# A change to a kernel

A Trainium2 kernel in raw Bass. Each change is traced through the code before it is run; then its result is given, and at the end why.

## The inputs

From the reference program:

~~~python
D_MODEL = 1024
BATCH = 1
SEQ = 512
DEPTH = 2
D_MIX = D_MODEL
SSD_WIDTH = D_MIX // 2
SSD_HEADDIM = 64
SSD_HEADS = SSD_WIDTH // SSD_HEADDIM
SSD_GROUPS = 2
SSD_HEADS_PER_GROUP = SSD_HEADS // SSD_GROUPS
SSD_STATE = 128
SSD_XBC = SSD_WIDTH + 2 * SSD_GROUPS * SSD_STATE
CONV_WIDTH = 4
CHUNK = 128
ATTN_WIDTH = D_MIX - SSD_WIDTH
DIFF_HEAD_DIM = 64
DIFF_HEADS = ATTN_WIDTH // (2 * DIFF_HEAD_DIM)
DIFF_V_DIM = 2 * DIFF_HEAD_DIM
ATTN_QK = DIFF_HEADS * 2 * DIFF_HEAD_DIM
ATTN_V = DIFF_HEADS * DIFF_V_DIM
Q_BLOCK = 128
ROPE_THETA = 10000.0
D_FF = -(-(8 * D_MODEL) // (3 * 256)) * 256
IN_SPLITS = (SSD_WIDTH, SSD_XBC, SSD_HEADS, ATTN_QK, ATTN_QK, ATTN_V)
D_IN_PROJ = SSD_WIDTH + SSD_XBC + SSD_HEADS + 2 * ATTN_QK + ATTN_V
ALPHA = (2 * DEPTH) ** 0.25
BETA = (8 * DEPTH) ** -0.25
N_MOD = 6
EPS = 1e-5
kernel_name = 'hymba_ssd_diffattn_deepnorm_adaln'
_drawn_inputs = setup_inputs
def setup_inputs(seed: int = 0) -> dict:
    key = jax.random.key(seed)
    ks = jax.random.split(key, 22)
    f32 = jnp.float32
    L = DEPTH
    def nrm(k, shape, scale):
        return jax.random.normal(k, shape, f32) * scale
    x = nrm(ks[0], (BATCH, SEQ, D_MODEL), 1.0)
    c = nrm(ks[1], (BATCH, D_MODEL), 1.0)
    w_mod = nrm(ks[2], (L, D_MODEL, N_MOD * D_MODEL), 0.01)
    b_mod = nrm(ks[3], (L, N_MOD * D_MODEL), 0.01)
    w_in = nrm(ks[4], (L, D_MODEL, D_IN_PROJ), D_MODEL ** -0.5)
    conv_w = nrm(ks[5], (L, CONV_WIDTH, SSD_XBC), CONV_WIDTH ** -0.5)
    conv_b = nrm(ks[6], (L, SSD_XBC), 0.02)
    dt0 = jnp.exp(jax.random.uniform(ks[7], (L, SSD_HEADS), f32, math.log(1e-3), math.log(1e-1)))
    dt_bias = dt0 + jnp.log(-jnp.expm1(-dt0))
    a_log = jnp.log(jax.random.uniform(ks[8], (L, SSD_HEADS), f32, 1.0, 16.0))
    d_skip = 1.0 + nrm(ks[9], (L, SSD_HEADS), 0.02)
    ssd_norm_w = 1.0 + nrm(ks[10], (L, SSD_WIDTH), 0.02)
    lam_qk = nrm(ks[11], (L, 4, DIFF_HEAD_DIM), 0.1)
    attn_norm_w = 1.0 + nrm(ks[12], (L, DIFF_V_DIM), 0.02)
    w_out = nrm(ks[13], (L, D_MIX, D_MODEL), BETA * D_MIX ** -0.5)
    ln1_g = 1.0 + nrm(ks[14], (L, D_MODEL), 0.02)
    ln1_b = nrm(ks[15], (L, D_MODEL), 0.02)
    w_gate_up = nrm(ks[16], (L, D_MODEL, 2 * D_FF), D_MODEL ** -0.5)
    w_down = nrm(ks[17], (L, D_FF, D_MODEL), BETA * D_FF ** -0.5)
    ln2_g = 1.0 + nrm(ks[18], (L, D_MODEL), 0.02)
    ln2_b = nrm(ks[19], (L, D_MODEL), 0.02)
    return {'x': x, 'c': c, 'w_mod': w_mod, 'b_mod': b_mod, 'w_in': w_in,
            'conv_w': conv_w, 'conv_b': conv_b, 'dt_bias': dt_bias, 'a_log': a_log,
            'd_skip': d_skip, 'ssd_norm_w': ssd_norm_w, 'lam_qk': lam_qk,
            'attn_norm_w': attn_norm_w, 'w_out': w_out, 'ln1_g': ln1_g, 'ln1_b': ln1_b,
            'w_gate_up': w_gate_up, 'w_down': w_down, 'ln2_g': ln2_g, 'ln2_b': ln2_b}
def setup_inputs(seed=0):
    import zlib
    import numpy as np
    out = dict(_drawn_inputs(seed))
    spreads = {}
    factors = {'b_mod': 3.553, 'conv_b': 5.262, 'd_skip': 8.0, 'ssd_norm_w': 8.0, 'attn_norm_w': 8.0}
    for name, (base, spread) in spreads.items():
        noise = np.random.default_rng([zlib.crc32(name.encode()), seed]).standard_normal(out[name].shape)
        drawn = base * np.exp(spread * noise) if base else spread * noise
        out[name] = __import__('jax').numpy.asarray(drawn.astype(out[name].dtype))
    for name, factor in factors.items():
        out[name] = (out[name] * factor).astype(out[name].dtype)
    return out
~~~

## The kernel

This version passes the check below. Parts that the changes do not touch are left out, as marked.

~~~python
import math
from contextlib import ExitStack
import numpy as np
import concourse.bass as bass
from concourse import mybir
F32 = mybir.dt.float32
F32R = mybir.dt.float32r
BF16 = mybir.dt.bfloat16
ALU = mybir.AluOpType
ACT = mybir.ActivationFunctionType
AXX = mybir.AxisListType.X
P = 128
LAYERS = 2
D = 1024
SEQ = 512
CH = SEQ // P
KD = D // P
HEADS = 8
HDIM = 64
AH = 4
D_FF = 2816
FT = D_FF // P
EPS = 1e-5
# ... lines 24 to 30 left out
MLP_G = FT // 2
U_MLP = 32
U_OUT = 24
U_DOWN = U_MLP + 4 * MLP_G
DOWN_SLABS = FT // 2
# ... lines 36 to 38 left out
MOD_A = [2] * 4 + [1] * 8 + [0] * 17 + [2, 2, 4]
MOD_DOWN = 12
C_BMOD, C_LN1G, C_LN1B, C_LN2G, C_LN2B = 0, 48, 56, 64, 72
C_CONVW, C_CONVB, C_ATTNW, C_DTB, C_ALOG, C_DSKIP = 80, 112, 120, 121, 129, 137
# ... lines 43 to 51 left out
def raw_of(l, u):
    if u >= UNITS:
        return raw_of(l + 1, u - UNITS)
    if l == 0:
# ... lines 56 to 59 left out
        at = front + sum(MOD_A) + U_MLP
# ... lines 61 to 68 left out
def group_of(u):
    if u < U_OUT:
        return u // 4, u % 4, 4
    if u < U_MLP:
        return G_OUT + (u - U_OUT) // 2, (u - U_OUT) % 2, 2
    if u < U_DOWN:
        return G_MLP + (u - U_MLP) // 4, u % 4, 4
    return NG - 2 + (u - U_DOWN) // DOWN_SLABS, (u - U_DOWN) % DOWN_SLABS, DOWN_SLABS
STEP_COUNT = AH * CH + 2
AHEAD_OF_OUT = 9
FIRST_STEP_AT = 39
Z_PAIR = U_OUT - 2
BETWEEN = {17: [("dt", 0)]}
# ... lines 82 to 98 stand in the diff
        base = nc.sbuf_base
        base += -base % 32
        used = [0]
        def place(name, shape, dt, at=None):
            size = int(np.prod(shape[1:])) * (2 if dt == BF16 else 4)
            off = used[0] if at is None else at
            if at is None:
                used[0] += size + (-size) % 32
            return nc.alloc_sbuf_tensor_at(name, shape, dt, offset=base + off)
        KB = 1024
        xr = place("residual", [P, KD, SEQ], F32)
# ... lines 110 to 123 left out
        yt = place("y_tok", [P, CH, SEQ], F32, F0 + 40 * KB)
# ... lines 125 to 138 left out
        ssdw_row = place("ssdw_row", [P, SEQ], F32, F0 + 84 * KB)
# ... lines 140 to 169 left out
        expa = place("expa", [P, LAYERS, HEADS], F32)
        lam = place("lam", [P, LAYERS, 4], F32)
# ... lines 172 to 177 stand in the diff
        assert base + used[0] <= nc.sbuf_usable_end, (used[0], nc.sbuf_usable_end - base)
        ps = ctx.enter_context(nc.psum_tensor("ps", [P, 8, SEQ], F32))
        def sem(name):
            return ctx.enter_context(nc.semaphore(name))
# ... lines 182 to 187 left out
        ssdw_loaded = sem("ssdw_loaded")
# ... lines 189 to 240 left out
        gated = sem("gated")
        gate_sq = sem("gate_sq")
# ... lines 243 to 248 stand in the diff
        qk_done = sem("qk_done")
        nb_ready = sem("nb_ready")
# ... lines 251 to 281 left out
        def wait_loaded(eng, r, it=0, step=0):
            eng.wait_ge(raw_loaded[r % RING], 16 * (r // RING + 1) + (16 * step // RING) * it)
# ... lines 284 to 297 left out
        def _(sp):
# ... lines 299 to 309 left out
            def room(r, it=0, step=0):
                if r >= RING:
                    sp.wait_ge(slab_split, r - RING + 1 + step * it)
# ... lines 313 to 329 left out
            for l in range(LAYERS):
# ... lines 331 to 335 left out
                for u in range(U_MLP):
# ... lines 337 to 340 left out
                    if u == 24:
                        sp.wait_ge(rope_done, 8 * (l + 1))
                        sp.dma_start(ssdw_row[:, :], ssdw[l]).then_inc(ssdw_loaded, 16)
# ... lines 344 to 359 left out
        def _(pe):
            def slab(l, u, act_hi, act_lo, ready, weights_move=False, bank_free=None, it=0, slabs=1):
                g, j, n = group_of(u)
                step = raw_step(l)
                k0 = 4 if g in (G_OUT + 2, G_OUT + 3) else 0
                pe.wait_ge(slab_split, raw_of(l, u + slabs - 1) + 1 + step * it)
# ... lines 366 to 397 left out
            def mod_reduce(i, it=0):
# ... lines 399 to 405 left out
                for j in range(4):
                    last = pe.matmul(ps[:, mod_bank(i), j:j + 1], macc[:, j * P:(j + 1) * P], ones[:, 0:1],
                                     start=True, stop=True)
                last.then_inc(mod_mm, 1)
            def dt_project(l):
                pe.wait_ge(wdt_ready, l + 1)
                for k in range(KD):
                    for i, (w, a) in enumerate([(wdt_hi, h_hi), (wdt_lo, h_hi), (wdt_hi, h_lo)]):
                        last = pe.matmul(ps[0:HEADS, 7, :], w[:, k, :], a[:, k, :], start=(k == 0 and i == 0),
                                         stop=(k == KD - 1 and i == 2))
                last.then_inc(dt_mm, 1)
            def dt_turn(l, _):
                pe.wait_ge(dt_copied, l + 1)
                for c in range(CH):
                    last = pe.transpose(ps[:, 7, c * HEADS:(c + 1) * HEADS], dtF[0:HEADS, c * P:(c + 1) * P],
                                        ident[0:HEADS, 0:HEADS])
                last.then_inc(dt_turned, 1)
# ... lines 423 to 426 left out
            def ssd_first(l, c):
# ... lines 428 to 440 left out
                for b in range(2):
# ... lines 442 to 444 left out
                    for e in range(4):
                        col = c * HEADS + 4 * b + e
                        last = pe.matmul(bank[:, e, :], dts[:, DAA, col:col + 1].to_broadcast([P, P]), tri,
                                         start=False, stop=(e == 3), skip_group_check=True)
                last.then_inc(ssd_p1, 1)
            def ssd_second(l, c):
# ... lines 451 to 456 left out
                if c > 0:
                    for g in range(2):
                        gd = slice(g * 256, (g + 1) * 256)
                        pe.matmul(ps[:, 5, gd], bcF[:, 2 + g, tok], state[:, gd], start=True, stop=True)
                pe.wait_ge(tok_copied, CH * l + c + 1)
                for g in range(2):
                    gd = slice(g * 256, (g + 1) * 256)
                    last = pe.matmul(ps[:, 6, gd], b_tok[:, c, g * P:(g + 1) * P], xdec[:, gd], start=True, stop=True)
                last.then_inc(ssd_p2, 1)
            def qk(l, t):
                i, h = divmod(t, AH)
                if t < AH:
                    pe.wait_ge(rope_done, 8 * l + AH + h + 1)
                    pe.wait_ge(kpad_ready, AH * l + h + 1)
                if t == 0:
                    pe.wait_ge(ssd_d2, CH * (l + 1))
                else:
                    pe.wait_ge(exp_done, 16 * l + t)
                n = (i + 1) * P
                for m in range(2):
                    pe.matmul(ps[:, 4 + m, 0:n], q[:, h, i * P:(i + 1) * P], kpad[:, m, h, 0:n], start=True, stop=False,
                              skip_group_check=True)
                    last = pe.matmul(ps[:, 4 + m, i * P:n], maskb[:, :], identb[:, :], start=False, stop=True,
                                     skip_group_check=True)
                last.then_inc(qk_done, 1)
            def turn_w(l, t):
# ... lines 483 to 488 left out
                for j in range(t // AH + 1):
                    last = pe.transpose(ps[:, 6, j * P:(j + 1) * P], prob[:, t % 2, 0, j * P:(j + 1) * P], ident)
                last.then_inc(wt_mm, 1)
            def pv(l, t):
# ... lines 493 to 499 left out
                for j in range(i + 1):
                    last = pe.matmul(ps[:, 7, h * P:(h + 1) * P], wT[:, t % 2, j, :], v[:, j, h * P:(h + 1) * P],
                                     start=(j == 0), stop=(j == i))
                last.then_inc(pv_done, 1)
            def turn_o(l, i):
                pe.wait_ge(o_scaled, CH * l + i + 1)
                pe.wait_ge(wt_ready, 16 * l + min(4 * i + 5, 16))
                for h in range(AH):
                    last = pe.transpose(ps[:, 6, h * P:(h + 1) * P], o_tok[:, h * P:(h + 1) * P], ident)
                last.then_inc(tro_mm, 1)
            def step_a(l, t):
                if t < 16:
                    qk(l, t)
                if 1 <= t <= 16:
                    turn_w(l, t - 1)
            def step_b(l, t):
                if t >= 5 and t % 4 == 1:
                    turn_o(l, (t - 5) // 4)
                if 1 <= t <= 16:
                    pv(l, t - 1)
# ... lines 520 to 525 stand in the diff
            def ln_sums(n):
                for i, (src, done) in enumerate(((s1, ln_s1), (s2, ln_s2))):
                    pe.wait_ge(done, (KD - 1) * (n + 1))
                    for c in range(CH):
                        last = pe.matmul(ps[:, 4, 4 * i + c:4 * i + c + 1], src[:, c * P:(c + 1) * P], meancol[:, :],
                                         start=True, stop=True)
                last.then_inc(ln_stats, 1)
            def ln_spread(n):
                for i in range(2):
                    pe.wait_ge(ln_diag, 2 * n + i + 1)
                    pe.matmul(ps[:, 5 + i, :], ones, diag[:, i, :, :], start=True, stop=True).then_inc(ln_rows, 1)
# ... lines 537 to 543 stand in the diff
            for l in range(LAYERS):
                def h_tile(k, e=2 * l):
# ... lines 546 to 562 left out
                }
                for u in range(U_MLP):
# ... lines 565 to 572 stand in the diff
                        step_b(l, STEP_COUNT - 1)
                    if l == 0:
# ... lines 575 to 577 left out
                    if u - 1 in (Z_PAIR, U_OUT + 4, U_OUT + 6):
                        continue
                    if u < U_OUT:
# ... lines 581 to 618 left out
        def _(act):
            chained = [0]
            def chain(ins):
                chained[0] += 1
                ins.then_inc(act_chain, 1)
                act.wait_ge(act_chain, chained[0])
            def hi(l, u, it=0):
                if UNITS * l + u >= LAYERS * UNITS:
                    return
                s = UNITS * l + u
                r = raw_of(l, u)
                wait_loaded(act, r, it, raw_step(l))
                wait_used(act, s - RING, it)
                act.activation(w_hi[:, s % RING, :, :], raw[:, r % RING, :, :], ACT.Copy).then_inc(hi_ready, 1)
            def affine(e, k):
# ... lines 634 to 643 left out
                act.activation(h32[:, k % 2, :], xr[:, k, :], ACT.Identity, bias=vecs[:, VB, k:k + 1],
                               scale=vecs[:, VG, k:k + 1]).then_inc(h32_ready, 1)
                act.wait_ge(h32_ready, 8 * e + k + 1)
                act.activation(h_hi[:, k, :], h32[:, k % 2, :], ACT.Copy).then_inc(h_hi_ready, 1)
            def conv_evac(l, t):
# ... lines 649 to 653 left out
                act.activation(dst, ps[:, t % 4, :], ACT.Identity, bias=prm[:, l, C_CONVB + t:C_CONVB + t + 1],
                               scale=prm[:, l, C_CONVW + 4 * t + 3:C_CONVW + 4 * t + 4]).then_inc(conv_raw, 1)
# ... lines 656 to 661 left out
            def qk_evac(l, t):
                act.wait_ge(bank_done, 4 * (NG * l + 2 + t // 4) + t % 4 + 1)
                dst = q[:, t, :] if t < 4 else kpad[:, 0, t - 4, :]
                act.activation(dst, ps[:, t % 4, :], ACT.Copy).then_inc(qk_raw, 1)
            def z_tanhs(l, c):
                act.wait_ge(bank_done, 4 * (NG * l + 5) + c + 1)
                act.activation(zs[:, c, :], ps[:, c, :], ACT.Tanh, scale=0.5).then_inc(z_tanh, 1)
            def gate_squares(l, c):
# ... lines 670 to 676 stand in the diff
                act.activation(xs_tok[:, c, :], ps[:, 6, :], ACT.Copy)
                act.activation(b_tok[:, c, :], ps[:, 7, 256:512], ACT.Copy).then_inc(tok_copied, 1)
                if c:
                    act.wait_ge(m_ready, CH * l + c)
                for hh in range(HEADS):
                    col = c * HEADS + hh
                    last = act.activation(lm[:, hh, :], ps[:, 4 + hh // 4, (hh % 4) * P:(hh % 4 + 1) * P], ACT.Exp,
                                          bias=dts[:, DN, col:col + 1])
                last.then_inc(l_ready, 1)
            def exps(l, t):
# ... lines 687 to 691 left out
                for m in range(2):
                    last = act.activation(prob[:, t % 2, m, 0:n], ps[:, 4 + m, 0:n], ACT.Exp,
                                          bias=att[:, 0, 2 * h + m:2 * h + m + 1], scale=0.125,
                                          accum_out=att[:, 1, 2 * h + m:2 * h + m + 1])
                last.then_inc(exp_done, 1)
            def wt_copy(l, t):
# ... lines 698 to 701 left out
                act.activation(wT[:, t % 2, 0:n, :], ps[:, 6, 0:n * P].rearrange("p (j t) -> p j t", j=n), ACT.Copy)\
                   .then_inc(wt_ready, 1)
            def o_squares(l, i):
                act.wait_ge(pv_done, 16 * l + 4 * i + 4)
                for h in range(AH):
# ... lines 707 to 713 stand in the diff
            def yo_high(l, i):
                act.wait_ge(tro_mm, CH * l + i + 1)
                act.activation(y_hi[:, 4:8, i * P:(i + 1) * P], ps[:, 6, :].rearrange("p (h t) -> p h t", h=4),
                               ACT.Copy, scale=awc[:, l:l + 1]).then_inc(yo_hi, 1)
            def o_root(l, t):
                root(att_v, CH * l + (t - 4) // 4 + 1, att_y0, 4)
            def step(l, t):
                if 1 <= t <= 16:
                    wt_copy(l, t - 1)
                if t < 16:
                    exps(l, t)
                if t >= 4 and t % 4 == 0:
                    o_squares(l, (t - 4) // 4)
                    if t != AHEAD_OF_OUT - 1:
                        o_root(l, t)
                if t >= 5 and t % 4 == 1:
                    yo_high(l, (t - 5) // 4)
            def squares(n, m):
                act.wait_ge(ln_r, 8 * n + m + 1)
                if m >= 2:
                    act.wait_ge(ln_s2, 7 * n + max(m - 2, 1))
                act.activation(sq[:, m % 2, :], xr[:, m, :], ACT.Square).then_inc(ln_sq, 1)
            def ln_head(n):
                root(ln_v, n + 1, ln_y0, 4)
            def mlp_evac(l, it, last=False):
                for j in range(2):
                    act.wait_ge(bank_done, 4 * (NG * l + G_MLP) + j + 1 + 4 * it)
                    act.activation(sq[:, j, :], ps[:, j, :], ACT.Tanh, scale=0.5).then_inc(mlp_th, 1)
                for j in range(2):
                    act.wait_ge(mlp_f, FT * l + j + 1 + 2 * it)
                    act.activation(f_hi[:, bass.ds(2 * it + j, 1), :], h32[:, j:j + 1, :], ACT.Copy).then_inc(f_hi_ready, 1)
# ... lines 745 to 753 left out
            for l in range(LAYERS):
                last = act.activation(expa[:, l, :], prm[:, l, C_ALOG:C_ALOG + HEADS], ACT.Exp)
# ... lines 756 to 762 left out
            for l in range(LAYERS):
                for u in range(U_MLP):
# ... lines 765 to 770 left out
                    if u == 20:
                        for c in range(CH):
                            act.wait_ge(bank_done, 4 * (NG * l + 4) + c + 1)
# ... lines 774 to 780 stand in the diff
                        affine(2 * l, 2 * u + 3)
                    if u == 0:
                        act.wait_ge(wdt_loaded, 16 * (l + 1))
                        act.activation(wdt_hi[:, :, :], wdt_raw[:, :, :], ACT.Copy).then_inc(wdt_hi_ready, 1)
                    if u == 4:
                        act.wait_ge(dt_mm, l + 1)
                        act.activation(dtF[0:HEADS, :], ps[0:HEADS, 7, :], ACT.Copy).then_inc(dt_copied, 1)
                        act.preload_act_table_set("natural_log_exp_and_others")
                        act.wait_ge(dt_abs, l + 1)
                        act.activation(dts[:, DE, :], dts[:, DA, :], ACT.Exp, scale=-1.0).then_inc(dt_exp, 1)
# ... lines 791 to 795 left out
                    if u == 7:
                        act.wait_ge(cs_ready, l + 1)
                        act.activation(dts[:, DEA, :], dts[:, DCS, :], ACT.Exp)
                        act.activation(dts[:, DDEC, :], dts[:, DDEC, :], ACT.Exp)
# ... lines 800 to 808 stand in the diff
                                           ACT.Copy).then_inc(ys_hi, 1)
                    for what, t in between(u):
                        if what == "first":
# ... lines 812 to 830 stand in the diff
                ln_head(2 * l)
                act.preload_act_table_set("exp_and_others")
                affine(2 * l + 1, 0)
                affine(2 * l + 1, 1)
                for j in range(4):
                    hi(l, U_MLP + j + 3)
# ... lines 837 to 839 left out
                with act.Fori(1, MLP_G) as g:
                    mlp_evac(l, g - 1)
                    for j in range(4):
                        hi(l, U_MLP + j + 3, it=g)
                for u in range(U_DOWN, UNITS):
# ... lines 845 to 855 stand in the diff
                ln_head(2 * l + 1)
                if l + 1 < LAYERS:
# ... lines 858 to 861 left out
        def _(pool):
# ... lines 863 to 877 left out
            def skip_term(l, c):
                pool.wait_ge(tok_copied, CH * l + c + 1)
                d = prm[:, l, C_DSKIP:C_DSKIP + HEADS].unsqueeze(2).to_broadcast([P, HEADS, HDIM])
                pool.tensor_tensor(yt[:, c, :].rearrange("p (h d) -> p h d", h=HEADS),
# ... lines 882 to 887 stand in the diff
                    pool.tensor_tensor(s2[:, :], sq[:, 0, :], sq[:, 1, :], ALU.add).then_inc(ln_s2, 1)
                elif m > 1:
                    pool.wait_ge(ln_s2, 7 * n + m - 1)
                    pool.tensor_tensor(s2[:, :], s2[:, :], sq[:, m % 2, :], ALU.add).then_inc(ln_s2, 1)
            def next_residual(e, k):
                pool.wait_ge(h_hi_ready, 8 * e + k + 1)
                if e == 0:
                    pool.tensor_scalar(xr[:, k, :], xr[:, k, :], ALPHA, 0.0, ALU.mult, ALU.add).then_inc(xa_ready, 1)
                else:
                    pool.tensor_scalar(xr[:, k, :], xr[:, k, :], vecs[:, VAG, k:k + 1], vecs[:, VAB, k:k + 1],
                                       ALU.mult, ALU.add).then_inc(xa_ready, 1)
            for k in range(KD):
                next_residual(0, k)
            for l in range(LAYERS):
# ... lines 902 to 913 left out
                skip_term(l, 3)
# ... lines 915 to 920 stand in the diff
                    next_residual(2 * l + 1, k)
# ... lines 922 to 927 left out
        def _(dve):
            chained = [0]
            def chain(ins, loop=0):
                chained[0] += 1
                ins.then_inc(dve_chain, 1)
                dve.wait_ge(dve_chain, chained[0] + loop)
            def split(l, u, it=0):
                if UNITS * l + u >= LAYERS * UNITS:
                    return
                s = UNITS * l + u
                r = raw_of(l, u)
                dve.wait_ge(hi_ready, s + 1 + 4 * it)
                dve.tensor_tensor(w_lo[:, s % RING, :, :], raw[:, r % RING, :, :], w_hi[:, s % RING, :, :].bitcast(F32),
                                  ALU.subtract).then_inc(slab_split, 1)
            def fold_mod(i, j, it=0, loop=0, at=0):
                if i < MOD_FRONT:
                    r = 4 * i + j
                elif i < 10:
                    r = at
                else:
                    r = raw_of(0, U_MLP + 4 * (i - 10) + j) + 1
                step = 8
                wait_loaded(dve, r, it, step)
                if j == 0:
                    if i:
                        dve.wait_ge(mod_mm, i + it)
                    chain(dve.tensor_scalar(macc[:, :], raw[:, r % RING, 0, :], cvec[:, 0:1], None, ALU.mult), loop)
                else:
                    dve.wait_ge(slab_split, r + step * it)
                    chain(dve.scalar_tensor_tensor(macc[:, :], raw[:, r % RING, 0, :], cvec[:, 2 * j:2 * j + 1], macc[:, :],
                                                   ALU.mult, ALU.add), loop)
                dve.scalar_tensor_tensor(macc[:, :], raw[:, r % RING, 1, :], cvec[:, 2 * j + 1:2 * j + 2], macc[:, :],
                                         ALU.mult, ALU.add).then_inc(slab_split, 1)
            def mod_bias(i, it=0):
                lb, blk = mod_block(i)
                dve.wait_ge(mod_mm, i + 1 + it)
                dst = modc[:, lb, bass.ds(4 * it + 4 * blk, 4)]
                bias = prm[:, lb, bass.ds(4 * it + 4 * blk, 4)]
                dve.tensor_tensor(dst, ps[:, mod_bank(i), 0:4], bias, ALU.add).then_inc(mod_col, 1)
            def mod_in_a(u):
                for i, j, r in mod_behind(u):
                    fold_mod(i, j, at=r)
                    if j == 1 and i not in (MOD_FRONT, 8):
                        mod_bias(i - 1)
            def h_low(e, k):
                dve.wait_ge(h_hi_ready, 8 * e + k + 1)
                dve.tensor_tensor(h_lo[:, k, :], h32[:, k % 2, :], h_hi[:, k, :].bitcast(F32), ALU.subtract)\
                   .then_inc(h_ready, 1)
            def gate_vector(n, gate):
                if n:
                    dve.wait_ge(xa_ready, 8 * (n + 1))
                chain(dve.tensor_scalar(vecs[:, VGP, :], gate, 1.0, None, ALU.add))
            def vectors(e):
                n = e - 1
                m = modc
                if n % 2 == 0:
                    l = n // 2
                    gate, sc, sh = m[:, l, 16:24], m[:, l, 32:40], m[:, l, 24:32]
                    g, b = prm[:, l, C_LN1G:C_LN1G + KD], prm[:, l, C_LN1B:C_LN1B + KD]
                else:
                    l = n // 2
                    dve.wait_ge(mod_col, 24)
                    gate = m[:, l, 40:48]
                    g, b = prm[:, l, C_LN2G:C_LN2G + KD], prm[:, l, C_LN2B:C_LN2B + KD]
                    if l + 1 < LAYERS:
                        sc, sh = m[:, l + 1, 8:16], m[:, l + 1, 0:8]
                if n % 2:
                    gate_vector(n, gate)
                else:
                    dve.wait_ge(mod_col, 10)
                if n == 2 * LAYERS - 1:
                    return
                chain(dve.tensor_scalar(vecs[:, VS, :], sc, 1.0, None, ALU.add))
                dve.tensor_scalar(vecs[:, VAG, :], g, ALPHA, None, ALU.mult)
                dve.tensor_scalar(vecs[:, VAB, :], b, ALPHA, None, ALU.mult)
                dve.tensor_tensor(vecs[:, VG, :], g, vecs[:, VS, :], ALU.mult)
                chain(dve.tensor_tensor(vecs[:, VB, :], b, vecs[:, VS, :], ALU.mult))
                dve.tensor_tensor(vecs[:, VB, :], vecs[:, VB, :], sh, ALU.add).then_inc(vec_ready, 1)
            def residual(n, m):
                l, w = divmod(n, 2)
                g = NG * l + (G_OUT + 2 if w == 0 else NG - 2) + m // 4
                dve.wait_ge(xa_ready, 8 * n + m + 1)
                dve.wait_ge(bank_done, 4 * g + m % 4 + 1)
                if w == 0 and m == 0:
                    dve.wait_ge(out_half, 8 * (l + 1))
                dve.scalar_tensor_tensor(xr[:, m, :], ps[:, m % 4, :], vecs[:, VGP, m:m + 1], xr[:, m, :], ALU.mult, ALU.add)\
                   .then_inc(ln_r, 1)
                dve.wait_ge(ln_r, 8 * n + m + 1)
                if m == 1:
                    dve.tensor_tensor(s1[:, :], xr[:, 0, :], xr[:, 1, :], ALU.add).then_inc(ln_s1, 1)
                elif m > 1:
                    dve.wait_ge(ln_s1, 7 * n + m - 1)
                    dve.tensor_tensor(s1[:, :], s1[:, :], xr[:, m, :], ALU.add).then_inc(ln_s1, 1)
            def last_square(n):
                dve.wait_ge(ln_sq, 8 * (n + 1))
                dve.wait_ge(ln_s2, 7 * n + KD - 2)
                dve.tensor_tensor(s2[:, :], s2[:, :], sq[:, (KD - 1) % 2, :], ALU.add).then_inc(ln_s2, 1)
            def residual_ssd(l, m):
                dve.wait_ge(xa_ready, 16 * l + m + 1)
                dve.wait_ge(bank_done, 4 * (NG * l + G_OUT + m // 4) + m % 4 + 1)
                dve.scalar_tensor_tensor(xr[:, m, :], ps[:, m % 4, :], vecs[:, VGP, m:m + 1], xr[:, m, :], ALU.mult, ALU.add)\
                   .then_inc(out_half, 1)
            def gate(l, c):
                dve.wait_ge(z_tanh, CH * l + c + 1)
# ... lines 1032 to 1043 stand in the diff
                chain(dve.tensor_copy(st, ps[:, 4, 0:8]))
                chain(dve.tensor_tensor(nrm[:, 3, 0:4], st[:, 0:4], st[:, 0:4], ALU.mult))
                dve.scalar_tensor_tensor(nrm[:, 0, 0:4], st[:, 4:8], EPS, nrm[:, 3, 0:4], ALU.add, ALU.subtract)\
                   .then_inc(ln_v, 1)
                dve.wait_ge(ln_y0, n + 1)
                newton(4)
                y = nrm[:, 3, 0:4]
# ... lines 1051 to 1053 left out
                chain(dve.scalar_tensor_tensor(nrm[:, 5, 0:4], st[:, 0:4], -1.0, y, ALU.mult, ALU.mult))
                dve.tensor_tensor(diag[:, 1, :, :], eye, nrm[:, 5, 0:4].unsqueeze(2).to_broadcast([P, CH, P]), ALU.mult)\
                   .then_inc(ln_diag, 1)
            def ln_tiles(n, ks):
                for k in ks:
                    dve.wait_ge(ln_rows, 2 * (n + 1))
                    chain(dve.tensor_tensor(xr[:, k, :], xr[:, k, :], ps[:, 5, :], ALU.mult))
                    dve.tensor_tensor(xr[:, k, :], xr[:, k, :], ps[:, 6, :], ALU.add).then_inc(ln_t, 1)
# ... lines 1062 to 1064 left out
            def conv(l, t):
# ... lines 1066 to 1070 left out
                for i in (2, 1, 0):
                    ins = dve.scalar_tensor_tensor(dst, conv_in[:, t, i:i + SEQ], w[:, i:i + 1], dst, ALU.mult, ALU.add)
# ... lines 1073 to 1075 left out
            def conv_end(l, t):
                dve.wait_ge(conv_tanh, 8 * l + t + 1)
                dst = xsF[:, t, :] if t < 4 else bcF[:, t - 4, :]
                dve.scalar_tensor_tensor(dst, conv_th[:, t % 2, :], 1.0, dst, ALU.add, ALU.mult).then_inc(conv_out, 1)
# ... lines 1080 to 1086 left out
            def dt_second(l):
                dve.wait_ge(dt_exp, l + 1)
                dve.tensor_scalar(dts[:, DW, :], dts[:, DE, :], 1.0, None, ALU.add).then_inc(dt_w, 1)
# ... lines 1090 to 1109 left out
            def ssd_mid(l, c):
# ... lines 1111 to 1119 left out
                for g in range(2):
                    cb = ps[:, 7, g * P:(g + 1) * P].unsqueeze(1).to_broadcast([P, 4, P])
                    last = dve.tensor_tensor(mm[:, 4 * g:4 * g + 4, :], lm[:, 4 * g:4 * g + 4, :], cb, ALU.mult)
                last.then_inc(m_ready, 1)
            def ssd_end(l, c):
# ... lines 1125 to 1131 left out
                if c:
                    chain(dve.tensor_tensor(heads(state[:, :]), heads(state[:, :]), per_head(dts[:, DTOT, cs]), ALU.mult))
                    dve.tensor_tensor(yt[:, c, :], yt[:, c, :], off, ALU.add)
                    dve.tensor_tensor(state[:, :], state[:, :], ps[:, 6, :], ALU.add).then_inc(ssd_d2, 1)
# ... lines 1136 to 1138 left out
            def rope_tile(l, t):
# ... lines 1140 to 1146 left out
                if t < 4:
                    dve.tensor_tensor(x, x, r, ALU.add).then_inc(rope_done, 1)
                else:
                    h = t - 4
                    dve.tensor_tensor(kpad[0:64, 0, h, :], x[0:64, :], r[0:64, :], ALU.add)
                    dve.tensor_tensor(kpad[64:128, 1, h, :], x[64:128, :], r[64:128, :], ALU.add).then_inc(rope_done, 1)
# ... lines 1153 to 1158 left out
            def combine(l, t):
# ... lines 1160 to 1167 left out
                dve.scalar_tensor_tensor(p0, p1, rs[:, 1:2], p0, ALU.mult, ALU.add).then_inc(w_ready, 1)
            def o_out(l, i):
# ... lines 1170 to 1174 left out
                dve.tensor_scalar(nrm[:, 0, 0:4], ssq[:, 0:4], 1.0 / P, EPS, ALU.mult, ALU.add).then_inc(att_v, 1)
            def o_scale(l, i):
                dve.wait_ge(att_y0, CH * l + i + 1)
                newton(4)
                o3 = o_tok[:, :].rearrange("p (h d) -> p h d", h=AH)
                dve.tensor_tensor(o3, o3, nrm[:, 3, 0:4].unsqueeze(2).to_broadcast([P, AH, P]), ALU.mult)\
                   .then_inc(o_scaled, 1)
            def yo_low(l, i):
                tok = slice(i * P, (i + 1) * P)
                dve.wait_ge(yo_hi, CH * l + i + 1)
# ... lines 1185 to 1203 stand in the diff
                    dve.scalar_tensor_tensor(sq[:, j, :], sq[:, j, :], 1.0, ps[:, j, :], ALU.add, ALU.mult).then_inc(mlp_a, 1)
                for j in range(2):
# ... lines 1206 to 1224 left out
            for l in range(LAYERS):
                last = dve.tensor_reduce(lam[:, l, 0:2], lamp[:, l, :, :], AXX, ALU.add)
            last.then_inc(lam_sums, 1)
# ... lines 1228 to 1236 left out
            for i in range(MOD_FRONT):
                for j in range(4):
                    if i or j:
                        fold_mod(i, j)
                mod_bias(i)
            dve.wait_ge(mod_col, MOD_FRONT)
            dve.tensor_scalar(vecs[:, VG, :], modc[:, 0, 8:16], 1.0, None, ALU.add)
            dve.tensor_copy(vecs[:, VB, :], modc[:, 0, 0:8]).then_inc(vec_ready, 1)
            for u in range(3):
                split(0, u)
                mod_in_a(u)
            h_low(0, 0)
            h_low(0, 1)
# ... lines 1250 to 1256 stand in the diff
                        if U_MLP <= u + 3 < U_MLP + 2:
                            fold_mod(10, u + 3 - U_MLP)
                    for i in (7, 9):
                        if u == MOD_LAST[i][0] - 1 and l == 0:
                            mod_bias(i)
                    if u < 3:
                        if l:
# ... lines 1264 to 1277 left out
                    if 5 <= u <= 12:
                        conv_end(l, u - 5)
# ... lines 1280 to 1298 stand in the diff
                            dve.tensor_tensor(y_lo[:, 0:4, tok], ps[:, c, :].rearrange("p (h t) -> p h t", h=4),
                                              y_hi[:, 0:4, tok].bitcast(F32), ALU.subtract).then_inc(ys_ready, 1)
                    for what, t in between(u):
                        if what == "first":
                            ssd_mid(l, t)
                        elif what == "second":
# ... lines 1305 to 1314 stand in the diff
                        if l == 0:
# ... lines 1316 to 1323 stand in the diff
                last_square(2 * l)
                split(l, U_MLP + 2)
                if l == 0:
                    fold_mod(10, 2)
                ln_scale(2 * l)
                ln_tiles(2 * l, [0, 1])
                def mlp_mod(j, it, loop):
                    if l:
                        return
                    fold_mod(10, (j + 3) % 4, it=it if j == 0 else it + 1, loop=loop)
                    if j == 2:
                        mod_bias(10, it)
# ... lines 1336 to 1344 left out
                with dve.Fori(1, MLP_G) as g:
                    loop = (g - 1) * (4 if l == 0 else 0)
                    mlp_end(l, g - 1)
                    for j in range(4):
                        split(l, U_MLP + j + 3, it=g)
# ... lines 1350 to 1352 left out
                    chained[0] = before + 4 * (MLP_G - 1)
                for u in range(U_DOWN, UNITS):
# ... lines 1355 to 1370 stand in the diff
                split(l, UNITS - 1 + 3)
                ln_scale(2 * l + 1)
                if l + 1 < LAYERS:
                    ln_tiles(2 * l + 1, [0, 1])
                else:
                    ln_tiles(2 * l + 1, range(KD))
                    dve.wait_ge(ln_t, 8 * 2 * LAYERS)
                    for k in range(KD):
                        dve.tensor_scalar(xr[:, k, :], xr[:, k, :], prm[:, l, C_LN2G + k:C_LN2G + k + 1],
                                          prm[:, l, C_LN2B + k:C_LN2B + k + 1], ALU.mult, ALU.add).then_inc(out_tile, 1)
# ... lines 1381 to 1431 left out
~~~

## The check

Each version is built for the chip and then run in the instruction-level simulator with its race detector on. The run must end, and the outputs must be finite and agree with the reference within bounds. A version can fail by a data race, a semaphore race, a deadlock, NaN or inf, wrong values, a read of memory that it has not written, or a refusal by the build. The simulator fills memory that was never written with NaN and refuses most reads of bytes that still belong to an earlier tile.

## Change 1, to the kernel above

~~~diff
--- before.py
+++ after.py
@@ -82,17 +82,26 @@
 for c in range(CH):
     BETWEEN[2 * (26 + 3 * c) + 1] = [("first", c)]
     BETWEEN[2 * (28 + 3 * c) + 1] = [("second", c)]
-for t in range(STEP_COUNT):
-    at = FIRST_STEP_AT + t - (t > AHEAD_OF_OUT)
-    if t != AHEAD_OF_OUT:
-        BETWEEN.setdefault(2 * at + 1, []).append(("step_a", t))
-        if t not in (AHEAD_OF_OUT - 1, STEP_COUNT - 1):
-            BETWEEN.setdefault(2 * at + 2, []).append(("step_b", t))
+for t in range(AHEAD_OF_OUT):
+    BETWEEN.setdefault(2 * (FIRST_STEP_AT + t) + 1, []).append(("step_a", t))
+    if t < AHEAD_OF_OUT - 1:
+        BETWEEN.setdefault(2 * (FIRST_STEP_AT + t) + 2, []).append(("step_b", t))
 for c in range(CH):
-    BETWEEN[4 * Z_PAIR + 2 * c + 1].append(("z", c))
+    BETWEEN[4 * Z_PAIR + 2 * c + 1].insert(0, ("z", c))
+BETWEEN[4 * U_OUT] = [("turn_w", AHEAD_OF_OUT - 1)]
+BETWEEN[4 * U_OUT + 1] = [("step_b", AHEAD_OF_OUT)]
+for t in range(AHEAD_OF_OUT + 1, STEP_COUNT - 1):
+    at = 4 * U_OUT + 2 * (t - AHEAD_OF_OUT)
+    BETWEEN[at] = [("step_a", t)]
+    BETWEEN[at + 1] = [("step_b", t)]
 ROPE_AT = {13: [0, 1], 14: [2], 15: [3], 16: [4], 17: [5], 18: [6], 19: [7]}
 def between(u):
     return [x for i in range(4) for x in BETWEEN.get(4 * u + i, [])]
+def hi_first(u):
+    return u < FIRST_STEP_AT // 2 + 1 or U_OUT + 4 <= u < U_MLP - 1
+def split_behind(u):
+    items = [x for x in between(u) if x[0] in ("step_a", "turn_w")]
+    return items[-1] if u == U_OUT - 1 else items[0]
 def kernel_body(nc, xT, ccol, w_mod, w_in, w_out, w_gu, w_down, par, ssdw, lamqk, wdt, consts, rope, outT):
     ctx = ExitStack()
     with ctx:
@@ -172,6 +181,7 @@
         awc = place("attn_w", [P, LAYERS], F32)
         att = place("att_small", [P, 4, 2 * AH], F32)
         nrm = place("norm_small", [P, 6, 8], F32)
+        nrs = place("norm_ssd_small", [P, 6, 8], F32)
         ssq = place("ssq", [P, 8], F32)
         vecs = place("ln_vecs", [P, 6, KD], F32)
         (VGP, VS, VG, VB, VAG, VAB) = range(6)
@@ -243,6 +253,9 @@
         ssd_v = sem("ssd_v")
         ssd_y0 = sem("ssd_y0")
         ys_scaled = sem("ys_scaled")
+        ys_scaled_act = sem("ys_scaled_act")
+        ys_weighted = sem("ys_weighted")
+        ssd_rstd = sem("ssd_rstd")
         trs_mm = sem("trs_mm")
         ys_hi = sem("ys_hi")
         ys_ready = sem("ys_ready")
@@ -520,6 +533,7 @@
             def turn_ys(l):
                 for c in range(CH):
                     pe.wait_ge(ys_scaled, CH * l + c + 1)
+                    pe.wait_ge(ys_scaled_act, CH * l + c + 1)
                     for j in range(4):
                         last = pe.transpose(ps[:, c, j * P:(j + 1) * P], yt[:, c, j * P:(j + 1) * P], ident)
                     last.then_inc(trs_mm, 1)
@@ -537,7 +551,7 @@
             def between_matmuls(l, u, quarter):
                 for what, t in BETWEEN.get(4 * u + quarter, []) if u < U_MLP else []:
                     {"dt": dt_turn, "first": ssd_first, "second": ssd_second, "step_a": step_a, "step_b": step_b,
-                     "z": lambda l, c: None}[what](l, t)
+                     "turn_w": turn_w, "z": lambda l, c: None}[what](l, t)
             pe.wait_ge(consts_ready, 1)
             for i in range(MOD_FRONT):
                 mod_reduce(i)
@@ -565,8 +579,7 @@
                     g = group_of(u)[0]
                     if u == U_OUT:
                         step_b(l, AHEAD_OF_OUT - 1)
-                        step_a(l, AHEAD_OF_OUT)
-                        step_b(l, AHEAD_OF_OUT)
+                        qk(l, AHEAD_OF_OUT)
                         turn_ys(l)
                     pair = u in (Z_PAIR, U_OUT + 4, U_OUT + 6)
                     if u == U_OUT + 4:
@@ -670,7 +683,7 @@
                 act.wait_ge(gated, CH * l + c + 1)
                 for g in range(2):
                     last = act.activation(zs[:, c, g * 256:(g + 1) * 256], yt[:, c, g * 256:(g + 1) * 256], ACT.Square,
-                                          accum_out=nrm[:, 5, 2 * c + g:2 * c + g + 1])
+                                          accum_out=nrs[:, 5, 2 * c + g:2 * c + g + 1])
                 last.then_inc(gate_sq, 1)
             def ssd_act(l, c):
                 act.wait_ge(ssd_p1, CH * l + c + 1)
@@ -707,7 +720,7 @@
                     last = act.activation(junk[:, h * P:(h + 1) * P], ps[:, 7, h * P:(h + 1) * P], ACT.Square,
                                           accum_out=ssq[:, h:h + 1])
                 last.then_inc(o_sq, 1)
-            def root(v_sem, value, y_sem, n):
+            def root(v_sem, value, y_sem, n, nrm=nrm):
                 act.wait_ge(v_sem, value)
                 chain(act.activation(nrm[:, 1, 0:n], nrm[:, 0, 0:n], ACT.Ln))
                 act.activation(nrm[:, 2, 0:n], nrm[:, 1, 0:n], ACT.Exp, scale=-0.5).then_inc(y_sem, 1)
@@ -774,7 +787,10 @@
                             act.activation(v[:, c, :], ps[:, c, :], ACT.Copy).then_inc(v_ready, 1)
                     if u == 19:
                         act.preload_act_table_set("natural_log_exp_and_others")
-                    if u not in (U_OUT - 1, U_MLP - 1):
+                    if u == 29:
+                        for m in range(4):
+                            squares(2 * l, m)
+                    if hi_first(u):
                         hi(l, u + 3)
                     if u < 3:
                         affine(2 * l, 2 * u + 2)
@@ -800,9 +816,13 @@
                         act.activation(dts[:, DTOT, :], ps[:, 7, 64:96], ACT.Exp).then_inc(cs_exp, 1)
                     if u == U_OUT:
                         act.preload_act_table_set("natural_log_exp_and_others")
+                        root(ssd_v, l + 1, ssd_y0, 8, nrs)
                         o_root(l, AHEAD_OF_OUT - 1)
-                        step(l, AHEAD_OF_OUT)
-                        root(ssd_v, l + 1, ssd_y0, 8)
+                        act.wait_ge(ssd_rstd, l + 1)
+                        for c in range(CH):
+                            act.wait_ge(ys_weighted, CH * l + c + 1)
+                            act.activation(yt[:, c, 256:512], yt[:, c, 256:512], ACT.Copy, scale=nrs[:, 3, 2 * c + 1:2 * c + 2])\
+                               .then_inc(ys_scaled_act, 1)
                         for c in range(CH):
                             act.wait_ge(trs_mm, CH * l + c + 1)
                             act.activation(y_hi[:, 0:4, c * P:(c + 1) * P], ps[:, c, :].rearrange("p (h t) -> p h t", h=4),
@@ -812,19 +832,20 @@
                             ssd_act(l, t)
                         elif what == "step_a":
                             step(l, t)
+                        elif what == "turn_w":
+                            step(l, t + 1)
                         elif what == "z":
                             z_tanhs(l, t)
                             if t:
                                 gate_squares(l, t - 1)
                             if t == CH - 1:
                                 gate_squares(l, t)
-                    if u == U_OUT - 1:
-                        hi(l, u + 3)
+                        if not hi_first(u) and u < U_MLP - 1 and (what, t) == split_behind(u):
+                            hi(l, u + 3)
+                    if u == U_OUT + 3:
+                        step(l, STEP_COUNT - 1)
                     if u == Z_PAIR - 1:
                         act.preload_act_table_set("exp_and_others")
-                    if u == 30:
-                        for m in range(4):
-                            squares(2 * l, m)
                 for m in range(4, 8):
                     squares(2 * l, m)
                 hi(l, U_MLP + 2)
@@ -845,11 +866,11 @@
                     if u == U_DOWN:
                         mlp_evac(l, MLP_G - 1)
                         act.preload_act_table_set("natural_log_exp_and_others")
+                    if u == U_DOWN + DOWN_SLABS - 1:
+                        for m in range(4):
+                            squares(2 * l + 1, m)
                     if u < UNITS - 1:
                         hi(l, u + 3)
-                    if u == U_DOWN + DOWN_SLABS:
-                        for m in range(4):
-                            squares(2 * l + 1, m)
                 for m in range(4, 8):
                     squares(2 * l + 1, m)
                 hi(l, UNITS - 1 + 3)
@@ -882,6 +903,11 @@
                                    xs_tok[:, c, :].rearrange("p (h d) -> p h d", h=HEADS), d, ALU.mult)\
                     .then_inc(skip_ready, 1)
                 pool.wait_ge(skip_ready, CH * l + c + 1)
+            def weigh(l, c):
+                if c == 0:
+                    pool.wait_ge(ssdw_loaded, 16 * (l + 1))
+                pool.wait_ge(gate_sq, CH * l + c + 1)
+                pool.tensor_tensor(yt[:, c, :], yt[:, c, :], ssdw_row[:, :], ALU.mult).then_inc(ys_weighted, 1)
             def sum_squares(n, m):
                 pool.wait_ge(ln_sq, 8 * n + m + 1)
                 if m == 1:
@@ -915,6 +941,8 @@
                 rotate(l, 7)
                 for h in range(1, AH):
                     pad(l, h)
+                for c in range(CH):
+                    weigh(l, c)
                 for m in range(KD - 1):
                     sum_squares(2 * l, m)
                 for k in range(KD):
@@ -1032,12 +1060,17 @@
                 dve.scalar_tensor_tensor(zs[:, c, :], zs[:, c, :], 1.0, ps[:, c, :], ALU.add, ALU.mult).then_inc(z_ready, 1)
                 dve.wait_ge(z_ready, CH * l + c + 1)
                 dve.scalar_tensor_tensor(yt[:, c, :], yt[:, c, :], 0.5, zs[:, c, :], ALU.mult, ALU.mult).then_inc(gated, 1)
-            def newton(w):
+            def newton(w, nrm=nrm, done=None, value=0):
                 v0, y0, a = nrm[:, 0, 0:w], nrm[:, 2, 0:w], nrm[:, 3, 0:w]
                 chain(dve.tensor_tensor(a, y0, y0, ALU.mult))
                 chain(dve.tensor_tensor(a, a, v0, ALU.mult))
                 chain(dve.tensor_scalar(a, a, -0.5, 1.5, ALU.mult, ALU.add))
-                chain(dve.tensor_tensor(a, a, y0, ALU.mult))
+                last = dve.tensor_tensor(a, a, y0, ALU.mult)
+                if done is None:
+                    chain(last)
+                else:
+                    last.then_inc(done, 1)
+                    dve.wait_ge(done, value)
             def ln_scale(n):
                 dve.wait_ge(ln_stats, n + 1)
                 st = nrm[:, 4, :]
@@ -1185,19 +1218,24 @@
                 dve.scalar_tensor_tensor(y_lo[:, 4:8, tok], ps[:, 6, :].rearrange("p (h t) -> p h t", h=4), awc[:, l:l + 1],
                                          y_hi[:, 4:8, tok].bitcast(F32), ALU.mult, ALU.subtract).then_inc(yo_ready, 1)
             def step(l, t):
+                last = t == STEP_COUNT - 1
                 if 1 <= t <= 16:
                     combine(l, t - 1)
+                if last:
+                    residual_ssd(l, 4)
                 if t >= 5 and t % 4 == 1:
                     o_scale(l, (t - 5) // 4)
+                if last:
+                    residual_ssd(l, 5)
                 if t < 16:
                     biggest(l, t)
                 if t >= 4 and t % 4 == 0:
                     o_out(l, (t - 4) // 4)
-                if t in (STEP_COUNT - 5, STEP_COUNT - 1):
-                    for m in range(4):
-                        residual_ssd(l, m if t == STEP_COUNT - 5 else 4 + m)
                 if t >= 5 and t % 4 == 1:
                     yo_low(l, (t - 5) // 4)
+                if last:
+                    residual_ssd(l, 6)
+                    residual_ssd(l, 7)
             def mlp_end(l, it):
                 for j in range(2):
                     dve.wait_ge(mlp_th, FT * l + j + 1 + 2 * it)
@@ -1250,7 +1288,10 @@
             for l in range(LAYERS):
                 e = 2 * l
                 for u in range(U_MLP):
-                    if u not in (U_OUT - 1, U_MLP - 1):
+                    if u == 29:
+                        for m in range(4):
+                            residual(2 * l, m)
+                    if hi_first(u):
                         split(l, u + 3)
                     if l == 0:
                         mod_in_a(u + 3)
@@ -1280,19 +1321,14 @@
                     if u == 7:
                         sums(l)
                     if u == U_OUT:
-                        step(l, AHEAD_OF_OUT)
                         dve.wait_ge(gate_sq, CH * (l + 1))
-                        dve.tensor_scalar(nrm[:, 0, :], nrm[:, 5, :], 1.0 / 256, EPS, ALU.mult, ALU.add).then_inc(ssd_v, 1)
+                        dve.tensor_scalar(nrs[:, 0, :], nrs[:, 5, :], 1.0 / 256, EPS, ALU.mult, ALU.add).then_inc(ssd_v, 1)
                         dve.wait_ge(ssd_y0, l + 1)
-                        newton(8)
-                        dve.wait_ge(ssdw_loaded, 16 * (l + 1))
+                        newton(8, nrs, ssd_rstd, l + 1)
                         for c in range(CH):
-                            for g in range(2):
-                                gd = slice(g * 256, (g + 1) * 256)
-                                last = dve.scalar_tensor_tensor(yt[:, c, gd], yt[:, c, gd],
-                                                                nrm[:, 3, 2 * c + g:2 * c + g + 1],
-                                                                ssdw_row[:, gd], ALU.mult, ALU.mult)
-                            last.then_inc(ys_scaled, 1)
+                            dve.wait_ge(ys_weighted, CH * l + c + 1)
+                            dve.tensor_scalar(yt[:, c, 0:256], yt[:, c, 0:256], nrs[:, 3, 2 * c:2 * c + 1], None, ALU.mult)\
+                               .then_inc(ys_scaled, 1)
                         for c in range(CH):
                             tok = slice(c * P, (c + 1) * P)
                             dve.wait_ge(ys_hi, CH * l + c + 1)
@@ -1305,10 +1341,17 @@
                             ssd_end(l, t)
                         elif what == "step_a":
                             step(l, t)
+                        elif what == "turn_w":
+                            step(l, t + 1)
                         elif what == "z":
                             gate(l, t)
-                    if u == U_OUT - 1:
-                        split(l, u + 3)
+                        if not hi_first(u) and u < U_MLP - 1 and (what, t) == split_behind(u):
+                            split(l, u + 3)
+                    if u == U_OUT + 1:
+                        for m in range(4):
+                            residual_ssd(l, m)
+                    if u == U_OUT + 3:
+                        step(l, STEP_COUNT - 1)
                     for t in ROPE_AT.get(u, []):
                         rope_tile(l, t)
                     if u == U_OUT:
@@ -1316,8 +1359,6 @@
                             dve.wait_ge(mod_col, 6)
                         gate_vector(2 * l, modc[:, l, 16:24])
                     if u == 30:
-                        for m in range(4):
-                            residual(2 * l, m)
                         vectors(2 * l + 1)
                 for m in range(4, 8):
                     residual(2 * l, m)
@@ -1355,16 +1396,18 @@
                     i = u - U_DOWN
                     if i == 0:
                         mlp_end(l, MLP_G - 1)
+                    if l == 0 and i == 10:
+                        mod_bias(23)
+                    if i == DOWN_SLABS - 1:
+                        vectors(2 * l + 2)
+                        for m in range(4):
+                            residual(2 * l + 1, m)
                     if i < 2 * DOWN_SLABS - 1:
                         split(l, u + 3)
                     if l == 0 and i + 3 < MOD_DOWN:
                         fold_mod(21 + (i + 3) // 4, (i + 3) % 4)
-                    if l == 0 and i in (2, 6, 10):
+                    if l == 0 and i in (2, 6):
                         mod_bias(21 + (i - 2) // 4)
-                    if i == 11:
-                        vectors(2 * l + 2)
-                        for m in range(4):
-                            residual(2 * l + 1, m)
                 for m in range(4, 8):
                     residual(2 * l + 1, m)
                 last_square(2 * l + 1)
~~~

### Trace

1. The hunks in order, without judgement.
 - Schedule: `BETWEEN` is rebuilt around `AHEAD_OF_OUT`. `("z", c)` moves in front of the step at its key, `turn_w` becomes an item, and `hi_first` and `split_behind` are new.
 - Buffer `nrs` [P, 6, 8], 192 bytes. Semaphores `ys_scaled_act`, `ys_weighted`, `ssd_rstd`.
 - PE: `turn_ys` waits on both scale semaphores. At u = 24 only `qk(l, 9)` precedes it.
 - ACT: squares accumulate into `nrs`, `root` takes a buffer, and half of `yt` is scaled on ACT. `hi(l, u + 3)` moves into the `between` loop for some u. `squares` moves from u = 30 to 29, and in the down phase from slab 11 to slab 10.
 - Pool: `weigh` multiplies `yt` by `ssdw_row`.
 - DVE: `newton` takes a buffer and a semaphore. `residual_ssd` and `residual` calls move. `split(l, u + 3)` moves into the `between` loop for some u. `mod_bias(23)` moves.

2. Schedule keys. With `FIRST_STEP_AT = 39`, `step_a` for t = 0..8 sits at 79, 81, ..., 95, and `step_b` for t = 0..7 at 80..94. The z keys 89, 91, 93, 95 all exist, so `insert` finds a list. Then 96 holds turn_w(8) and 97 step_b(9). For t = 10..16, `step_a` sits at 98..110 and `step_b` at 99..111. step_a(17) would do nothing, and step_b(17) stays at the start of u = 28. Every step is issued once.

3. `hi_first(u)` is true for u < 20 and for 28, 29, 30. For u = 20..27 the first item of `split_behind` exists: t = 1, 3, 5, (last) 8, turn_w(8), 11, 13, 15. u = 31 issues none, and the call after the loop supplies slab 34. Each `hi` and `split` is thus issued once.

4. `nrs`: row 5 is written at columns 2c + g, all eight, before `gate_sq` reaches 4(l+1). Row 0 follows on DVE, rows 1 and 2 on ACT through `root`, and row 3 through `newton`. ACT reads row 3 after `act.wait_ge(ssd_rstd, l + 1)`. No unwritten byte is read. Keeping `nrm` apart matters because o_out(1) has already filled `nrm[:, 0, 0:4]`; the separate buffer closes that.

5. Does `weigh` race on `yt`? Gate writes it and increments `gated`. ACT squares it after that and increments `gate_sq`. Pool waits `gate_sq`, writes, and increments `ys_weighted`. DVE then takes columns 0:256 and ACT columns 256:512, which are disjoint. PE waits for both semaphores. Pool touches SBUF only, which suits the Trainium skill's rule that GpSimd cannot reach PSUM. Closed.

6. Can `ssdw_loaded` be late? SP issues it at its u = 24 after `rope_done`. The splits through slab 26 precede the new DVE wait, and slab 26 could not be split before SP had loaded slab 24. No cycle shows here.

7. The z items now precede the step on ACT and DVE. If PE ran step_a(5) before bank 0 finished, turn_w(4) would wait on a combine queued behind gate(0). The order inside the pair is in left-out lines, so this stays open and carries no weight.

8. u = 24. PE: step_b(8), qk(9), turn_ys. qk(9) needs exp_done 9, from exps(8) at u = 23. ACT's o_root(8) needs `att_v` from o_out(1) in DVE step(8). The DVE scaling needs only ACT and Pool. turn_w(8) then waits on DVE step(9), which follows the y_lo writes; those need turn_ys and ACT's y_hi copies. Closed.

9. End of u = 27 on DVE: residual 4, o_scale(3), residual 5, yo_low(3), then 6 and 7. turn_o(3) comes first in PE's u = 28, so yo_low(3) does not depend on a bank that 6 or 7 must free. Closed.

10. The moved splits against `slab_split`. DVE's loop now reads:
 `if hi_first(u): split(l, u + 3)`
 `if l == 0: mod_in_a(u + 3)`
 and, for u = 20..27, `split(l, u + 3)` later inside `for what, t in between(u)`. Does any modulation slab lie behind slabs 23..30, so that its fold now runs ahead of the slab's split?

11. `MOD_A = [2] * 4 + [1] * 8 + [0] * 17 + [2, 2, 4]` gives entries 0..3 two each, 4..11 one each, 12..28 none, 29 two, 30 two, 31 four. The total is 24, six blocks of four, i = 4..9 if `MOD_FRONT` is 4. That agrees with `elif i < 10` and with the exception `i not in (MOD_FRONT, 8)`. The sixteen pieces before entry 29 fill i = 4..7, so slab 29 carries (8, 0) and (8, 1).

12. Raw order: the prologue does `split(0, u)` then `mod_in_a(u)`, and the MLP form is `raw_of(0, U_MLP + ...) + 1`, so a modulation slab stands behind its weight slab. The body of `mod_behind` is left out; its name and these uses agree. Let R = raw_of(0, 29). The pieces are R+1 and R+2.

13. DVE at l = 0, u = 26. `hi_first(26)` is false: 26 < 20 fails and 28 <= 26 fails. Splits through slab 28 were issued by u = 25. Each split and each fold adds one, so `slab_split` is R.
 - fold_mod(8, 0): j = 0 waits only for the load and `mod_mm` 8. Its second instruction raises `slab_split` to R + 1.
 - fold_mod(8, 1) executes `dve.wait_ge(slab_split, r + step * it)` with r = R + 2 and it = 0.
 The count stands at R + 1. The missing increment is that of `split(0, 29)`, which sits later on this same DVE queue, behind step_a(13).

14. Could another engine supply it? In the printed lines only `split` and `fold_mod` increment `slab_split`, and both run on DVE. ACT's `hi` raises `hi_ready` only. The Trainium skill's PSUM page says the VectorE queue is strict FIFO, so the later split cannot overtake the wait. The value R + 2 is never reached.

15. Why the earlier code escaped: it deferred only u = 23 and u = 31. Slab 26 has `MOD_A[26] = 0`, so no fold ran ahead of a deferred split. At u = 20..25 the new order is harmless too, since entries 23..28 are zero. At u = 27 the same shape recurs for slab 30, but DVE does not get there. Layer 1 skips `mod_in_a`.

16. Consequences: PE's pair at u = 28 needs `slab_split` past slab 29, ACT waits on DVE maxima for step 13, and SP's ring fills. All stop. PE banks, Pool and `nrs` showed no earlier fault.

17. Weighing: the self-wait in step 13 is fixed by program order and met on every schedule, in layer 0 at u = 26. The pair order in step 7 is unresolved and, if bad, would also be a hang. No race or uninitialised read showed before that point. The forecast is a deadlock with DVE waiting on `slab_split` for a split queued behind the wait.

Verdict before the run: it deadlocks (chance of passing: 5 in 100).

### Result

The version deadlocked.

~~~text
DeadlockException: Deadlock detected!
simulate(): machine quiescent with 17 timeline(s) still parked — deadlock:
  core 0 I-1681: parked on SemWait { wait: SyncWait { sync_type: semaphore, id: 177, ant_name: Some("w_ready"), wait_mode: sem_ge_imm, wait_value: Some(13), wait_reg: None }, receive_overhead_ns: 12 }
  core 0 I-248: parked on SemWait { wait: SyncWait { sync_type: semaphore, id: 111, ant_name: Some("slab_split"), wait_mode: sem_ge_imm, wait_value: Some(63), wait_reg: None }, receive_overhead_ns: 0 }
  core 0 I-5378: parked on SemWait { wait: SyncWait { sync_type: semaphore, id: 178, ant_name: Some("wt_mm"), wait_mode: sem_ge_imm, wait_value: Some(13), wait_reg: None }, receive_overhead_ns: 4 }
  core 0 I-6499: parked on SemWait { wait: SyncWait { sync_type: semaphore, id: 191, ant_name: Some("ln_sq"), wait_mode: sem_ge_imm, wait_value: Some(1), wait_reg: None }, receive_overhead_ns: 8 }
  core 0 I-7424: parked on SemWait { wait: SyncWait { sync_type: semaphore, id: 111, ant_name: Some("slab_split"), wait_mode: sem_ge_imm, wait_value: Some(63), wait_reg: None }, receive_overhead_ns: 7 }
[cut]
~~~

## Trying a fix

Step 13 found this: DVE's fold_mod(8, 1) waits for `slab_split` 63 before `split(0, 29)`; PE (`w_ready` 13) and ACT (`wt_mm` 13) follow. The message is cut. `hi_first` must cover u = 26 and 27, whose slabs 29 and 30 carry folds.

~~~diff
--- before.py
+++ after.py
@@ -99,5 +99,5 @@
     return [x for i in range(4) for x in BETWEEN.get(4 * u + i, [])]
 def hi_first(u):
-    return u < FIRST_STEP_AT // 2 + 1 or U_OUT + 4 <= u < U_MLP - 1
+    return u < FIRST_STEP_AT // 2 + 1 or U_OUT + 2 <= u < U_MLP - 1
 def split_behind(u):
     items = [x for x in between(u) if x[0] in ("step_a", "turn_w")]
~~~

At u = 26 and 27 ACT and DVE again issue slabs 29 and 30 before the steps, so each split precedes its folds, as in the passing kernel. Slabs 23 to 28 keep the deferral and carry no folds. Each slab is still issued once. The earlier splits wait only for matmuls whose interleaved steps are already queued. A fault in the unreached tail, such as the moved residuals or `mod_bias(23)`, remains the main risk. Chance of passing: 77 in 100.

The patched version passed the check.

The run confirms that issuing slabs 29 and 30 early ends the hang, and that the moved residuals and `mod_bias(23)` pass with it; the patched version was not run on a chip. It cures the fault, giving up the deferral at u = 26 and 27 in both layers. "must cover" is too strong: the wait asks only that each split stands ahead of its folds, so `mod_in_a` could instead follow the deferred split. "wait only for matmuls" omits `wait_loaded` and guesses at `wait_used`, which is left out.

## Why change 1 failed

The rule comes from the code: `slab_split` counts raw slabs in ring order, and `fold_mod` with j > 0 waits for every earlier raw slab. With four front blocks (inferred), raw_of(0, 29) = 16 + 29 + 16 = 61. Before the change, the split at u = 26 stood directly ahead of `mod_in_a(u + 3)`. A chip would hang too: the Trainium skill's PSUM page makes VectorE's queue strict FIFO (not run).

The trace in hindsight. Steps 10 to 14 decided it. Step 16 is false in "ACT waits on DVE maxima for step 13": `step` runs `wt_copy(l, t - 1)` before `exps`, and the message shows the wait on `wt_mm`, so ACT stands on PE's transpose for step 12. PE itself was parked before its u = 28. Step 1 is inexact in "only `qk(l, 9)` precedes it": `step_b(l, AHEAD_OF_OUT - 1)` also stands before `turn_ys(l)` at u = 24, as step 8 says. The doubt in step 7 is settled for layer 0 by progress to step 13, and for the simulator by the patched version, which keeps that order. Step 11 rested on `MOD_FRONT` being 4 and step 12 on the unprinted `mod_behind`; the printed wait value agrees with both.

To carry over. When a change moves one instruction that raises an in-order count to a later place on its queue, check every wait on that count left in front of it, using the table that says where such waits occur (here the nonzero `MOD_A` entries 29 and 30).
